# Prologue staging of the transposed PEER keys through DRAM, the first key load, and the order of Exp and projection copies in the tail step

A Trainium2 kernel in raw Bass, reviewed for correctness before it was run.

## The reference

~~~python
import math
import jax
import jax.numpy as jnp
from jax import lax
import numpy as np
D_MODEL = 1024
BATCH = 1
SEQ = 512
DEPTH = 2
MIX_WIDTH = D_MODEL
GDN_HEADS = 4
GDN_DK = D_MODEL // 8
GDN_DV = D_MODEL // 8
GDN_CONV = 4
GDN_CHUNK = 64
GDN_QK = GDN_HEADS * GDN_DK
GDN_V = GDN_HEADS * GDN_DV
SC_WIDTH = D_MODEL // 4
SC_CONV = 3
DIFF_HEADS = 4
DIFF_DV = D_MODEL // 16
DIFF_DQK = DIFF_DV // 2
DIFF_QK = DIFF_HEADS * 2 * DIFF_DQK
DIFF_V = DIFF_HEADS * DIFF_DV
ATTN_BLOCK = 128
REL_BUCKETS = 32
REL_MAX_DIST = 128
PEER_HEADS = 8
PEER_KEYS = 128
PEER_EXPERTS = PEER_KEYS * PEER_KEYS
PEER_TOPK = 16
PEER_DKEY = D_MODEL // 4
PEER_BLOCK = 128
EPS = 1e-6
IN_SPLITS = (GDN_QK, GDN_QK, GDN_V, GDN_V, GDN_HEADS, GDN_HEADS,
             SC_WIDTH, SC_WIDTH, SC_WIDTH,
             DIFF_QK, DIFF_QK, DIFF_V)
IN_WIDTH = 2 * GDN_QK + 2 * GDN_V + 2 * GDN_HEADS + 3 * SC_WIDTH + 2 * DIFF_QK + DIFF_V
kernel_name = 'hybrid_gdn_shortconv_diffattn_peer'
def rms_norm(x, gain):
    xf = x.astype(jnp.float32)
    y = xf * lax.rsqrt(jnp.mean(xf * xf, axis=-1, keepdims=True) + EPS)
    return (y * gain.astype(jnp.float32)).astype(x.dtype)
def l2_norm(x):
    xf = x.astype(jnp.float32)
    return (xf * lax.rsqrt(jnp.sum(xf * xf, axis=-1, keepdims=True) + EPS)).astype(x.dtype)
def causal_depthwise_conv(x, w):
    width, ch = w.shape
    return lax.conv_general_dilated(
        x, w[:, None, :].astype(x.dtype), window_strides=(1,), padding=[(width - 1, 0)],
        dimension_numbers=('NWC', 'WIO', 'NWC'), feature_group_count=ch)
def gated_delta_rule(q, k, v, g, beta):
    b, s, h, dk = q.shape
    dv = v.shape[-1]
    nc = s // GDN_CHUNK
    f32 = jnp.float32
    def chunks(t):
        t = t.reshape((b, nc, GDN_CHUNK, h) + t.shape[3:])
        return jnp.moveaxis(t, (1, 3), (0, 2))
    qc = chunks(q.astype(f32) * (dk ** -0.5))
    kc = chunks(k.astype(f32))
    vc = chunks(v.astype(f32))
    gc = jnp.cumsum(chunks(g.astype(f32)), axis=-1)
    bc = chunks(beta.astype(f32))
    idx = jnp.arange(GDN_CHUNK)
    tril = idx[:, None] >= idx[None, :]
    strict = idx[:, None] > idx[None, :]
    decay = jnp.exp(jnp.where(tril, gc[..., :, None] - gc[..., None, :], -jnp.inf))
    kb = kc * bc[..., None]
    vb = vc * bc[..., None]
    lower = jnp.where(strict, jnp.einsum('nbhid,nbhjd->nbhij', kb, kc) * decay, 0.0)
    eye = jnp.eye(GDN_CHUNK, dtype=f32)
    tmat = lax.linalg.triangular_solve(eye + lower, jnp.broadcast_to(eye, lower.shape),
                                       left_side=True, lower=True, unit_diagonal=True)
    u = jnp.einsum('nbhij,nbhjd->nbhid', tmat, vb)
    w = jnp.einsum('nbhij,nbhjd->nbhid', tmat, kb * jnp.exp(gc)[..., None])
    qk_intra = jnp.where(tril, jnp.einsum('nbhid,nbhjd->nbhij', qc, kc) * decay, 0.0)
    def step(state, inp):
        q_i, k_i, u_i, w_i, g_i, a_i = inp
        v_new = u_i - jnp.einsum('bhcd,bhde->bhce', w_i, state)
        o = (jnp.einsum('bhcd,bhde->bhce', q_i * jnp.exp(g_i)[..., None], state)
             + jnp.einsum('bhij,bhje->bhie', a_i, v_new))
        g_last = g_i[..., -1]
        state = (state * jnp.exp(g_last)[..., None, None]
                 + jnp.einsum('bhcd,bhce->bhde', k_i * jnp.exp(g_last[..., None] - g_i)[..., None], v_new))
        return state, o
    state0 = jnp.zeros((b, h, dk, dv), f32)
    _, o = lax.scan(step, state0, (qc, kc, u, w, gc, qk_intra))
    return jnp.moveaxis(o, (0, 2), (1, 3)).reshape(b, s, h, dv)
def gdn_mixer(q, k, v, z, b_logit, a_logit, conv_w, a_log, dt_bias, out_norm):
    bsz, s, _ = q.shape
    dt = q.dtype
    qkv = jax.nn.silu(causal_depthwise_conv(jnp.concatenate([q, k, v], axis=-1), conv_w))
    q, k, v = jnp.split(qkv, [GDN_QK, 2 * GDN_QK], axis=-1)
    q = l2_norm(q.reshape(bsz, s, GDN_HEADS, GDN_DK))
    k = l2_norm(k.reshape(bsz, s, GDN_HEADS, GDN_DK))
    v = v.reshape(bsz, s, GDN_HEADS, GDN_DV)
    beta = jax.nn.sigmoid(b_logit.astype(jnp.float32))
    g = -jnp.exp(a_log.astype(jnp.float32)) * jax.nn.softplus(a_logit.astype(jnp.float32) + dt_bias.astype(jnp.float32))
    o = gated_delta_rule(q, k, v, g, beta)
    o = rms_norm(o, out_norm) * jax.nn.silu(z.reshape(bsz, s, GDN_HEADS, GDN_DV).astype(jnp.float32))
    return o.reshape(bsz, s, GDN_V).astype(dt)
def short_conv_mixer(gate_b, gate_c, hx, conv_w):
    return gate_b * causal_depthwise_conv(gate_c * hx, conv_w)
def rel_bucket(rel):
    max_exact = REL_BUCKETS // 2
    n = jnp.maximum(rel, 0)
    large = max_exact + (jnp.log(jnp.maximum(n, max_exact).astype(jnp.float32) / max_exact)
                         / math.log(REL_MAX_DIST / max_exact) * (REL_BUCKETS - max_exact)).astype(jnp.int32)
    large = jnp.minimum(large, REL_BUCKETS - 1)
    return jnp.where(n < max_exact, n, large)
def diff_attention(q, k, v, q_gain, k_gain, lam_params, subln, rel_bias, lambda_init):
    bsz, s, _ = q.shape
    f32 = jnp.float32
    q = rms_norm(q.reshape(bsz, s, DIFF_HEADS, 2, DIFF_DQK), q_gain) * (DIFF_DQK ** -0.5)
    k = rms_norm(k.reshape(bsz, s, DIFF_HEADS, 2, DIFF_DQK), k_gain)
    v = v.reshape(bsz, s, DIFF_HEADS, DIFF_DV)
    lp = lam_params.astype(f32)
    lam = jnp.exp(jnp.sum(lp[0] * lp[1])) - jnp.exp(jnp.sum(lp[2] * lp[3])) + lambda_init
    nqb = s // ATTN_BLOCK
    qb = q.reshape(bsz, nqb, ATTN_BLOCK, DIFF_HEADS, 2, DIFF_DQK).transpose(1, 0, 3, 4, 2, 5)
    kt = k.transpose(0, 2, 3, 1, 4)
    vt = v.transpose(0, 2, 1, 3)
    k_pos = jnp.arange(s)
    def block(args):
        q_blk, i = args
        q_pos = i * ATTN_BLOCK + jnp.arange(ATTN_BLOCK)
        rel = q_pos[:, None] - k_pos[None, :]
        bias = jnp.moveaxis(rel_bias[rel_bucket(rel)], -1, 0).astype(f32)
        logits = jnp.einsum('bhmqd,bhmkd->bhmqk', q_blk, kt).astype(f32) + bias[None, :, None]
        logits = jnp.where(rel >= 0, logits, -jnp.inf)
        p = jax.nn.softmax(logits, axis=-1)
        attn = p[:, :, 0] - lam * p[:, :, 1]
        return jnp.einsum('bhqk,bhkd->bhqd', attn.astype(vt.dtype), vt)
    o = lax.map(block, (qb, jnp.arange(nqb)))
    o = o.transpose(1, 0, 3, 2, 4).reshape(bsz, s, DIFF_HEADS, DIFF_DV)
    o = rms_norm(o, subln) * (1.0 - lambda_init)
    return o.reshape(bsz, s, DIFF_V)
def peer_ffn(x, w_q, sub_keys, u_tab, v_tab):
    bsz, s, d = x.shape
    t = bsz * s
    xf = x.reshape(t, d)
    q = (xf @ w_q).reshape(t, PEER_HEADS, 2, PEER_DKEY // 2)
    scores = jnp.einsum('thpd,hpnd->thpn', q, sub_keys).astype(jnp.float32)
    s_top, i_top = lax.top_k(scores, PEER_TOPK)
    cand = (s_top[:, :, 0, :, None] + s_top[:, :, 1, None, :]).reshape(t, PEER_HEADS, PEER_TOPK * PEER_TOPK)
    cand_idx = (i_top[:, :, 0, :, None] * PEER_KEYS + i_top[:, :, 1, None, :]).reshape(t, PEER_HEADS, PEER_TOPK * PEER_TOPK)
    best, pos = lax.top_k(cand, PEER_TOPK)
    expert_idx = jnp.take_along_axis(cand_idx, pos, axis=-1)
    gates = jax.nn.softmax(best, axis=-1)
    nb = t // PEER_BLOCK
    def block(args):
        x_blk, idx_blk, g_blk = args
        hid = jax.nn.gelu(jnp.einsum('td,thkd->thk', x_blk, u_tab[idx_blk]), approximate=False)
        coef = (g_blk * hid.astype(jnp.float32)).astype(x_blk.dtype)
        return jnp.einsum('thk,thkd->td', coef, v_tab[idx_blk])
    out = lax.map(block, (xf.reshape(nb, PEER_BLOCK, d),
                          expert_idx.reshape(nb, PEER_BLOCK, PEER_HEADS, PEER_TOPK),
                          gates.reshape(nb, PEER_BLOCK, PEER_HEADS, PEER_TOPK)))
    return out.reshape(bsz, s, d)
def setup_inputs(seed: int = 0) -> dict:
    key = jax.random.key(seed)
    ks = jax.random.split(key, 20)
    f32 = jnp.float32
    def nrm(k, shape, scale):
        return jax.random.normal(k, shape, f32) * scale
    dt = jnp.exp(jax.random.uniform(ks[6], (DEPTH, GDN_HEADS), f32, math.log(1e-3), math.log(1e-1)))
    return {
        'x': nrm(ks[0], (BATCH, SEQ, D_MODEL), 1.0),
        'rel_bias': nrm(ks[1], (REL_BUCKETS, DIFF_HEADS), 0.5),
        'attn_norm': 1.0 + nrm(ks[2], (DEPTH, D_MODEL), 0.02),
        'w_in': nrm(ks[3], (DEPTH, D_MODEL, IN_WIDTH), D_MODEL ** -0.5),
        'gdn_conv': nrm(ks[4], (DEPTH, GDN_CONV, 2 * GDN_QK + GDN_V), GDN_CONV ** -0.5),
        'gdn_a_log': jnp.log(jax.random.uniform(ks[5], (DEPTH, GDN_HEADS), f32, 1.0, 16.0)),
        'gdn_dt_bias': dt + jnp.log(-jnp.expm1(-dt)),
        'gdn_out_norm': 1.0 + nrm(ks[7], (DEPTH, GDN_DV), 0.02),
        'sc_conv': nrm(ks[8], (DEPTH, SC_CONV, SC_WIDTH), SC_CONV ** -0.5),
        'diff_q_norm': 1.0 + nrm(ks[9], (DEPTH, DIFF_DQK), 0.02),
        'diff_k_norm': 1.0 + nrm(ks[10], (DEPTH, DIFF_DQK), 0.02),
        'diff_lambda': nrm(ks[11], (DEPTH, 4, DIFF_DQK), 0.1),
        'diff_subln': 1.0 + nrm(ks[12], (DEPTH, DIFF_DV), 0.02),
        'w_out': nrm(ks[13], (DEPTH, MIX_WIDTH, D_MODEL), MIX_WIDTH ** -0.5),
        'ffn_norm': 1.0 + nrm(ks[14], (DEPTH, D_MODEL), 0.02),
        'peer_wq': nrm(ks[15], (DEPTH, D_MODEL, PEER_HEADS * PEER_DKEY), D_MODEL ** -0.5),
        'peer_keys': nrm(ks[16], (DEPTH, PEER_HEADS, 2, PEER_KEYS, PEER_DKEY // 2), (PEER_DKEY // 2) ** -0.5),
        'peer_u': nrm(ks[17], (DEPTH, PEER_EXPERTS, D_MODEL), D_MODEL ** -0.5),
        'peer_v': nrm(ks[18], (DEPTH, PEER_EXPERTS, D_MODEL), 0.25),
    }
def reference(x, rel_bias, attn_norm, w_in, gdn_conv, gdn_a_log, gdn_dt_bias, gdn_out_norm,
              sc_conv, diff_q_norm, diff_k_norm, diff_lambda, diff_subln, w_out, ffn_norm,
              peer_wq, peer_keys, peer_u, peer_v):
    offsets = np.cumsum(IN_SPLITS)[:-1].tolist()
    h = x
    for l in range(DEPTH):
        lambda_init = 0.8 - 0.6 * math.exp(-0.3 * l)
        n = rms_norm(h, attn_norm[l])
        proj = n @ w_in[l]
        gq, gk, gv, gz, gb, ga, sb, sc, sh, dq, dk, dv = jnp.split(proj, offsets, axis=-1)
        y_gdn = gdn_mixer(gq, gk, gv, gz, gb, ga, gdn_conv[l], gdn_a_log[l], gdn_dt_bias[l], gdn_out_norm[l])
        y_sc = short_conv_mixer(sb, sc, sh, sc_conv[l])
        y_diff = diff_attention(dq, dk, dv, diff_q_norm[l], diff_k_norm[l], diff_lambda[l],
                                diff_subln[l], rel_bias, lambda_init)
        mixed = jnp.concatenate([y_gdn.astype(h.dtype), y_sc.astype(h.dtype), y_diff.astype(h.dtype)], axis=-1)
        h = h + mixed @ w_out[l]
        h = h + peer_ffn(rms_norm(h, ffn_norm[l]), peer_wq[l], peer_keys[l], peer_u[l], peer_v[l])
    return h
_drawn_inputs = setup_inputs
def setup_inputs(seed=0):
    import zlib
    import numpy as np
    out = dict(_drawn_inputs(seed))
    spreads = {}
    factors = {'gdn_out_norm': 3.085, 'diff_q_norm': 3.234, 'diff_k_norm': 3.213, 'diff_subln': 3.407}
    for name, (base, spread) in spreads.items():
        noise = np.random.default_rng([zlib.crc32(name.encode()), seed]).standard_normal(out[name].shape)
        drawn = base * np.exp(spread * noise) if base else spread * noise
        out[name] = jnp.asarray(drawn.astype(out[name].dtype))
    for name, factor in factors.items():
        out[name] = (out[name] * factor).astype(out[name].dtype)
    return out
~~~

## The kernel before

This version passed the check below.

Parts that the change does not touch are left out, as marked.

~~~python
import math
from contextlib import ExitStack
import concourse.bass as bass
import numpy as np
from concourse import mybir
P = 128
D = 1024
SEQ = 512
DEPTH = 2
TILES = SEQ // P
PAIRS = DEPTH * TILES
KC = D // P
EPS = 1e-6
GH = 4
TAPS = 4
SC_TAPS = 3
IN_W = 3592
C_Z, C_B, C_A, C_SC, C_DQ, C_DV = 1536, 2048, 2052, 2056, 2824, 3336
BLK = IN_W // 8
BUCKETS = 32
MASK_ROW = BUCKETS
ROWS_OH = 64
MASKED = -1e30
GW = 1024
STRIP = 512
STRIP_IN = 640
EXPERTS = 16384
TOPK = 16
PH = 8
K = PH * TOPK
UNIT = 4
HALF = K // 2
NV = HALF // UNIT
SLOTS = 15
HELD = (('wq', 0, 0), ('wq', 0, 2), ('wq', 0, 4), ('wq', 0, 6), ('wq', 1, 0), ('wq', 1, 2), ('wq', 1, 4), ('wq', 1, 6))
LEVELS = 7
WSLOTS = 4
PG, PA, P_CW, P_SW, P_ON, P_QG, P_SUB, P_NA, P_DT, P_LAM = 0, 1024, 1032, 1080, 1086, 1214, 1278, 1342, 1346, 1350
P_W = 1351
MODE = ("solo", "follow") + ("lead", "follow") * 3
FRONT = {0: (0,), 2: (2, 3), 4: (4, 5), 6: (6, 7)}
BACK = {0: (1,)}
TAILS = {t: (t,) for t in range(PAIRS)}
# ... lines 44 to 47 left out
WIDE = 2
PIECES = 8
PIECE = KC // PIECES * WIDE * 512
OUT_ORDER = (4, 5, 0, 1, 2, 3, 6, 7)
# ... lines 52 to 93 left out
BANKS = 4
WEIGHTS = [(t, kind, g, who) for t in range(PAIRS) for kind, g, who in weights_of(t)]
FIRST_ITEM = {(kind, g, k): PIECES * i for i, (t, kind, g, who) in enumerate(WEIGHTS) for k in who}
PRODUCT = {banks_of(kind, g, who)[-1]: PIECES * i + PIECES for i, (t, kind, g, who) in enumerate(WEIGHTS)}
HELD_AT = {}
# ... lines 99 to 102 left out
EARLY = 5 * PIECES
# ... lines 104 to 118 left out
LOADS, ARRIVES = buffers()
ALL_BANKS = [n for t in range(PAIRS) for n in order_of_banks(t)]
BANK = {n: (i % BANKS, i // BANKS + 1) for i, n in enumerate(ALL_BANKS)}
FIRST_OUT = banks_of("op", 0, TAILS[0])
BANK.update({"ba.0": (BANKS + 1, 1), FIRST_OUT[0]: (BANKS, 1), FIRST_OUT[1]: (BANKS + 1, 2)})
FULL = {}
# ... lines 125 to 128 left out
TIMES = {"mx_ready": LEVELS, "eg_ready": 3, "gate_arg": 2, "g_ready": 2, "lg_ready": 8, "exp_ready": 8, "attn_ready": 4,
# ... lines 130 to 132 left out
SELECT = ""
PLAN = {
# ... lines 135 to 153 left out
                out[t].append((where, kind, n[kind] // per_tile[kind], n[kind] % per_tile[kind], row))
                n[kind] += 1
                row += {"U": 1, "V": UNIT}.get(kind, 0)
    assert all(n[k] == PAIRS * per_tile[k] for k in n), n
    return out
ORDER = schedule()
ROWS = [(kind, k, n) for t in ORDER for _, kind, k, n, _ in ORDER[t] for _ in range({"U": 1, "V": UNIT}.get(kind, 0))]
OUTPUT_AT = {"lg0": (0, 1, 2, 3), "y": (4, 5), "pv0": (6,), "pv1": (7,), "pv3": (8, 9, 10, 11)}
STRIPS_AT = {"kbT": 0, "X0": 1, "D1": 2, "D2": 3}
STRIPS_BACK = {"X0": 0, "L1": 1, "L2": 2, "L3": 3}
KEYS_AT = {"L4": (0,), "D4": (1,), "D5": (2,), "D6": (3,), "wT": (4,), "nm": (5, 6, 7)}
KEYS_BACK = {"L6": (0, 1), "wT": (2,), "vn": (3,), "y": (4,), "mT": (5, 6, 7)}
QUARTER = P // UNIT
WBUFS = 4
AHEAD = 2
def build(nc, x, rel_bias, attn_norm, w_in, gdn_conv, gdn_a_log, gdn_dt_bias, gdn_out_norm, sc_conv, diff_q_norm,
          diff_k_norm, diff_lambda, diff_subln, w_out, ffn_norm, peer_wq, peer_keys, peer_u, peer_v,
          bucket_onehot, out, strip_scr, keys_scr, par_scr, proj_scr):
    f32, i32, u32 = mybir.dt.float32, mybir.dt.int32, mybir.dt.uint32
    ALU = mybir.AluOpType
    ACT = mybir.ActivationFunctionType
    AX = mybir.AxisListType.X
    ctx = ExitStack()
    with ctx:
        def sb(name, cols, dt=f32):
            return ctx.enter_context(nc.sbuf_tensor(name, [P, cols], dt))
        def sem(name):
            return ctx.enter_context(nc.semaphore(name))
        hbuf = sb("hbuf", TILES * D)
        ring = sb("ring", SLOTS * D)
        held = sb("held", len(HELD) * PIECE)
        par1, lam2, taps, sctaps, keys_in = ring[:, 0:P_W], ring[:, 2368:2624], ring[:, 2688:4224], ring[:, 4224:4480], ring[:, 4480:8576]
        bucket_of, bias_of, bias_wide, sketch, keys_out = ring[:, 8576:9600], ring[:, 9600:9604], ring[:, 9664:10176], ring[:, 10240:10896], ring[:, 11008:15104]
        sT_first, xs_first, gates_w, gates_in = ring[:, 1408:2176], ring[:, 2176:2436], ring[:, 15104:15168], ring[:, 15168:15176]
        gbc_first, ya_first, yb_first = ring[:, 2688:3200], ring[:, 3200:3456], ring[:, 3456:3712]
        wring = sb("wring", WSLOTS * PIECE)
        nT = sb("nT", D)
        n2A = sb("n2A", D)
        proj, projB = sb("proj", IN_W), sb("projB", IN_W)
        par = sb("par", P_W)
        state = sb("state", GH * P)
        strip = sb("strip", 4 * STRIP)
        keyT = sb("keyT", 2 * SEQ)
        vcache = sb("vcache", TILES * 256)
        ident = sb("ident", P)
        triu = sb("triu", P)
        ones = sb("ones", P)
        depth = sb("depth", P)
        stack = sb("stack", QUARTER)
        wv = sb("wv", WBUFS * UNIT * QUARTER)
        idxU, idxR = (sb("idxU0", K, i32), sb("idxU1", K, i32)), sb("idxR", K, i32)
        gateU = (sb("gateU0", K), sb("gateU1", K))
        hid, coefR = sb("hid", K), sb("coefR", K)
        small = sb("small", 224)
        ar = sb("arena", 4096)
        work = [ctx.enter_context(nc.psum_tensor(f"work{b}", [P, 512], f32)) for b in range(BANKS)]
        accs = ctx.enter_context(nc.psum_tensor("accs", [P, D], f32))
        n2U = ctx.enter_context(nc.psum_tensor("n2U", [P, D], f32))
        acc = [accs[:, 512 * c:512 * c + 512] for c in range(2)]
        idle = acc + [n2U[:, 512 * c:512 * c + 512] for c in range(2)]
        work += idle[2:]
        S = {n: sem(n) for n in (
            "var_ready", "sd_ready", "h1_copied", "h2_copied", "ssq1_ready", "ssq2_ready", "normed1", "normed2",
            "conv_done", "silu_done", "gate_arg", "gate_exp", "gate_ln", "g_ready", "gc_ready",
            "eg_ready", "et_arg", "et_ready", "qk_scaled", "kb_ready", "qg_ready", "kd_ready", "mx_ready", "TT_ready",
            "at_ready", "z_silu", "y_ready", "ysc_ready", "dqk_ready", "kv_stored",
            "lg_ready", "exp_ready", "attn_ready", "yd_ready", "acc_read", "gb_sig",
            "dve_chain", "par_loaded", "keys_loaded", "gates_arg", "gates_exp", "gelu_ready", "gated", "coef_ready")}
        full = [sem(f"bank_full{b}") for b in range(BANKS + len(FIRST_OUT))]
        free = [sem(f"bank_free{b}") for b in range(BANKS + len(FIRST_OUT))]
        row_in = [sem(f"row{r}") for r in range(SLOTS)]
        idx_first = sem("idx_first")
        usedU, usedV, idx_ready, idxR_ready, blocks_ready = sem("usedU"), sem("usedV"), sem("idx_ready"), sem("idxR_ready"), sem("blocks_ready")
        wrow = [sem(f"weights{i}") for i in range(WSLOTS)]
        held_in = [sem(f"held{i}") for i in range(len(HELD))]
        w_used = sem("w_used")
        act_end, pe_end, step_go, dve_drained, drained_tick = sem("act_end"), sem("pe_end"), sem("step_go"), sem("dve_drained"), sem("pool_tick")
        out_done, out_ready = sem("out_done"), sem("out_ready")
        pro_load, pro_bias, pro_misc, pro_pool, pro_dve, pro_pe, pro_scr, pro_done = (sem(n) for n in (
            "pro_load", "pro_bias", "pro_misc", "pro_pool", "pro_dve", "pro_pe", "pro_scr", "pro_done"))
        pro_key, pro_keyT, pro_act, pro_exp, pro_lam = (sem(n) for n in ("pro_key", "pro_keyT", "pro_act", "pro_exp", "pro_lam"))
        pro_strip, pro_gain, pro_taps, pro_rest = sem("pro_strip"), sem("pro_gain"), sem("pro_taps"), sem("pro_rest")
        pro_gates = sem("pro_gates")
        pro_chain, met, pro_ffn = sem("pro_chain"), sem("steps_met"), sem("pro_ffn")
        def v3(ap, b, c):
            return ap.rearrange("p (b c) -> p b c", b=b, c=c)
        def rep(ap, axis, n):
            s = list(ap.shape)
            return ap.unsqueeze(axis).to_broadcast(s[:axis] + [n] + s[axis:])
        def layer(j):
            return j // TILES
        def cut(ap, size, i):
            return ap[:, i * size:(i + 1) * size]
        conv_x, conv_y, sT, xs = ar[:, 0:1572], ar[:, 1572:3108], ar[:, 3108:3876], ar[:, 0:260]
        sq, kb, qhT, khT, kbT, qgT = ar[:, 0:1024], ar[:, 1024:1536], ar[:, 1536:2048], ar[:, 2048:2560], ar[:, 2560:3072], ar[:, 3072:3584]
        mxb, tm, mxa, xm, lt, et = ar[:, 0:512], ar[:, 512:1024], qhT, khT, kbT, ar[:, 3584:4096]
        ttm = proj[:, 0:512]
        gbc, nwT, vnew, osb = proj[:, 0:512], mxb, xm, mxa
        qn, kn, vb = proj[:, 0:512], proj[:, 512:1024], proj[:, 1024:1536]
        nTk = n2A[:]
        lgs, aTs, qTa, dsq = ar[:, 2048:4096], ar[:, 0:1024], n2A[:, 0:256], n2A[:, 256:768]
        od, odsq = proj[:, 0:256], proj[:, 256:512]
        keysT, qTp, cand, onehot, junk = ar[:, 0:2048], ar[:, 2048:4096], ar[:, 0:2048], ar[:, 2048:4096], nT[:]
        def best_of(k):
            return raw(k)[:, 2816:2944]
        second = projB[:, 0:D]
        ssq, var, sd, rstd = small[:, 0:16], small[:, 16:32], small[:, 32:48], small[:, 48:64]
        beta, xa, g, ga1, ga2 = small[:, 64:68], small[:, 68:72], small[:, 72:76], small[:, 76:80], small[:, 80:84]
        gc, gl, eg, egl, ed, gdif = small[:, 84:88], small[:, 88:92], small[:, 92:96], small[:, 96:100], small[:, 100:104], small[:, 104:108]
        lmax, lneg, lsum, lrec = small[:, 108:116], small[:, 116:124], small[:, 124:132], small[:, 132:140]
        lcoef, gsum = small[:, 140:144], small[:, 146:154]
        grec = small[:, 154:162]
        hist, shist, iota16, spare = small[:, 162:198], small[:, 198:202], small[:, 202:218], small[:, 218:220]
        w_in_d = w_in.rearrange("l (k p) n -> l p k n", p=P)
        w_out_d = w_out.rearrange("l (k p) n -> l p k n", p=P)
        wq_d = peer_wq.rearrange("l (k p) n -> l p k n", p=P)
        uT = peer_u.rearrange("l e d -> (l e) d")
        vT = peer_v.rearrange("l e d -> (l e) d")
        def wslot(i, n):
            deep, b = KC // PIECES, ARRIVES[i][0]
            buf = cut(wring, PIECE, b) if b < WSLOTS else cut(held, PIECE, b - WSLOTS)
            return buf[:, 0:deep * n].rearrange("p (k n) -> p k n", k=deep)
        def piece_in(i):
            b, count = ARRIVES[i]
            return (wrow + held_in)[b], count
        def steps(step):
            for t in range(PAIRS):
                step(t)
            step(PAIRS)
        def raw(k):
            return (proj, projB)[k % 2]
        def n2(k):
            return n2A
        def mixed(k, piece):
            kc = OUT_ORDER[piece]
            return nT[:, kc * P:(kc + 1) * P]
        def normed(k, kc):
            return nT[:, kc * P:(kc + 1) * P]
        def par_of(l):
            return (par[:], par1)[l]
        def halves(ap, c):
            return ap[:, HALF * c:HALF * c + HALF].rearrange("p (j q) -> p q j", q=UNIT)
        def quarter(i):
            return slice(QUARTER * i, QUARTER * i + QUARTER)
        def columns(c, o):
            return slice(HALF * c + NV * o, HALF * c + NV * o + NV)
        def row_count(row):
            return 16 * (row // SLOTS + 1)
        def first_columns(k, c):
            return k == 0 and c == 0
        def keys_wide(k):
            return P * (k % TILES + 1)
        block = ctx.enter_context(nc.Block())
        @block.sync
        def _(sp):
            h3, x3 = hbuf[:].rearrange("p (t d) -> p t d", t=TILES), x[0].rearrange("(t p) d -> p t d", p=P)
            sp.dma_start(h3[:, 0:1], x3[:, 0:1]).then_inc(pro_load, 16)
            sp.dma_start(par[:, PA:PA + KC], attn_norm[0].rearrange("(k p) -> p k", p=P), allow_slow_non_contiguous=True).then_inc(pro_gain, 16)
            sp.dma_start(bucket_of[0:ROWS_OH], bucket_onehot).then_inc(pro_bias, 16)
            sp.dma_start(bias_of[0:BUCKETS], rel_bias).then_inc(pro_bias, 16)
            def tables():
                sp.wait_ge(pro_act, 8)
                for h in range(4):
                    sp.dma_start(strip_scr[h][:, 0:STRIP_IN], keys_out[:, h * GW:h * GW + STRIP_IN]).then_inc(pro_scr, 16)
                sp.wait_ge(pro_scr, 16 * 4)
                for h in range(4):
                    src = strip_scr[h].rearrange("p n -> (p n)")[127:127 + P * (GW - 1)].rearrange("(p n) -> p n", n=GW - 1)[:, 0:STRIP]
                    sp.dma_start(strip[:, h * STRIP:(h + 1) * STRIP], src).then_inc(pro_strip, 16)
                sp.wait_ge(pro_done, 1)
                sp.wait_ge(pro_ffn, 32)
                sp.dma_start(par_scr[1], par1).then_inc(pro_scr, 16)
            for i in range(PIECES * len(WEIGHTS)):
                t, kind, g, who = WEIGHTS[i // PIECES]
                k0 = OUT_ORDER[i % PIECES] if kind == "op" else i % PIECES
                if i == 4 * PIECES:
                    sp.dma_start(v3(keys_in, 32, P), peer_keys.rearrange("l h p n d -> n (l h p) d")).then_inc(pro_key, 16)
                    sp.dma_start(h3[:, 1:TILES], x3[:, 1:TILES]).then_inc(pro_rest, 16)
                if i == EARLY:
                    tables()
                if i not in LOADS:
                    continue
                b, last = LOADS[i]
                if last is not None:
                    sp.wait_ge(w_used, last + 1)
                src, n = {"pj": (w_in_d, WIDE * BLK), "op": (w_out_d, WIDE * 512), "wq": (wq_d, WIDE * 512)}[kind]
                sp.dma_start(wslot(i, n), src[layer(who[0]):layer(who[0]) + 1, :, k0:k0 + KC // PIECES, n * g:n * g + n].rearrange("o p k n -> p (o k) n")
                             ).then_inc((wrow + held_in)[b], 16)
            out_d = out[0].rearrange("(t p) d -> p t d", p=P)
            sp.wait_ge(out_ready, 1)
            sp.dma_start(out_d[:, 0:TILES - 1], h3[:, 0:TILES - 1]).then_inc(out_done, 16)
            sp.wait_ge(out_ready, 2)
            sp.dma_start(out_d[:, TILES - 1:TILES], h3[:, TILES - 1:TILES]).then_inc(out_done, 16)
            sp.wait_ge(out_done, 32)
        @block.gpsimd
        def _(pool):
            n = [0]
            def link(ins):
                n[0] += 1
                ins.then_inc(pro_pool, 1)
                pool.wait_ge(pro_pool, n[0])
            link(nc.gpsimd.memset(spare, 0.0))
            link(nc.gpsimd.memset(ident[:], 0.0))
            link(nc.gpsimd.affine_select(out=ident[:], in_=ident[:], compare_op=ALU.not_equal, fill=1.0, base=0, pattern=[[-1, P]], channel_multiplier=1))
            link(nc.gpsimd.memset(ones[:], 1.0))
            link(nc.gpsimd.affine_select(out=triu[:], in_=ones[:], compare_op=ALU.is_ge, fill=0.0, base=0, pattern=[[1, P]], channel_multiplier=-1))
            link(nc.gpsimd.affine_select(out=sketch[:, 0:128], in_=ones[:], compare_op=ALU.is_gt, fill=0.0, base=0, pattern=[[1, P]], channel_multiplier=-1))
            link(nc.gpsimd.iota(sketch[:, 128:256].bitcast(i32), [[1, P]], base=0, channel_multiplier=0))
            link(nc.gpsimd.iota(sketch[:, 256:384].bitcast(i32), [[0, P]], base=0, channel_multiplier=1))
            link(nc.gpsimd.iota(sketch[:, 640:656].bitcast(i32), [[1, TOPK]], base=0, channel_multiplier=0))
            link(nc.gpsimd.memset(keyT[:], 0.0))
            link(nc.gpsimd.memset(vcache[:], 0.0))
            link(nc.gpsimd.memset(state[:], 0.0))
            link(nc.gpsimd.memset(hist, 0.0))
            link(nc.gpsimd.memset(shist, 0.0))
            for l in range(DEPTH):
                if l:
                    pool.dma_start(par_of(l)[:, PA:PA + KC], attn_norm[l].rearrange("(k p) -> p k", p=P), allow_slow_non_contiguous=True).then_inc(pro_misc, 16)
                for d, src in ((P_ON, gdn_out_norm[l]), (P_QG, diff_q_norm[l]), (P_QG + 32, diff_k_norm[l]), (P_SUB, diff_subln[l]),
                               (P_NA, gdn_a_log[l]), (P_DT, gdn_dt_bias[l])):
                    w = src.shape[0]
                    pool.dma_start(par_of(l)[:, d:d + w], src.partition_broadcast(P)).then_inc(pro_misc, 16)
                pool.dma_start(lam2[:, l * P:l * P + P], diff_lambda[l].rearrange("a b -> (a b)").partition_broadcast(P)).then_inc(pro_misc, 16)
                if l == 0:
                    pool.dma_start(taps[0:8], gdn_conv.rearrange("l t c -> (l t) c")).then_inc(pro_misc, 16)
                    pool.dma_start(sctaps[0:6], sc_conv.rearrange("l t c -> (l t) c")).then_inc(pro_misc, 16)
            pool.wait_ge(pro_done, 1)
            for l in range(DEPTH):
                pool.dma_start(par_of(l)[:, PG:PG + D], ffn_norm[l].partition_broadcast(P)).then_inc(pro_ffn, 16)
            seen = {"U": 0, "V": 0}
            def slot_free(row):
                if row < SLOTS:
                    return
                kind, k, n = ROWS[row - SLOTS]
                done = {"U": K, "V": 2 * NV}[kind] * k + n + 1
                if seen[kind] >= done:
                    return
                seen[kind] = done
                pool.wait_ge({"U": usedU, "V": usedV}[kind], done)
            def gather(table, idx, row):
                s = row % SLOTS
                nc.gpsimd.indirect_dma_start(ring[:, s * D:(s + 1) * D], None, table, bass.IndirectOffsetOnAxis(ap=idx, axis=0)).then_inc(row_in[s], 16)
            def step(t):
                for _, kind, k, n, row in ORDER[t]:
                    if kind == "U":
                        early = first_columns(k, n // HALF)
                        if early and n == 0:
                            pool.wait_ge(idx_first, 1)
                        if n % HALF == (HALF // 2 if early else 0):
                            pool.wait_ge(idx_ready, nth("idx_ready", k, n // HALF + 1))
                        slot_free(row)
                        gather(uT, idxU[k % 2][:, n:n + 1], row)
                    if kind == "V":
                        if n % NV == 0:
                            pool.wait_ge(idxR_ready, nth("idxR_ready", k, n // NV + 1))
# ... lines 408 to 412 left out
        def _(act):
# ... lines 414 to 521 left out
                            o = ((h % 2) * 2 + m) * 512
                            nc.scalar.activation(lgs[:, o:o + wide], lgs[:, o:o + wide], ACT.Exp, bias=lneg[:, 2 * h + m:2 * h + m + 1],
                                                 accum_out=lsum[:, 2 * h + m:2 * h + m + 1]).then_inc(S["exp_ready"], 1)
                        if h:
                            mix(f"at{h}")
                            empty(f"aT{h-1}.{k}", aTs[:, 512 * ((h - 1) % 2):512 * ((h - 1) % 2) + wide], wide)
                            empty(f"pv{h-1}.{k}", od[:, 64 * (h - 1):64 * h], 64, scale=lrec[:, 2 * h - 2:2 * h - 1])
                    empty(f"aT3.{k}", aTs[:, 512:512 + wide], wide)
                    table(ACT.Sqrt)
                    empty(f"pv3.{k}", od[:, 192:256], 64, scale=lrec[:, 6:7])
                    mix("pv3")
                    root(4)
                    empty(f"zT.{k}", nT[:, 768:1024], 256)
                if t == 0:
                    proj_out(0)
                    empty("ba.0", gates_in, 8)
                    exps()
                    act.wait_ge(S["gate_arg"], 1)
                    nc.scalar.activation(ga1, ga1, ACT.Exp).then_inc(S["gate_exp"], 1)
                    act.wait_ge(S["gate_arg"], 2)
                    nc.scalar.activation(ga2, ga1, ACT.Ln).then_inc(S["gate_ln"], 1)
                    nc.scalar.activation(beta, gates_in[:, 0:4], ACT.Sigmoid).then_inc(S["gb_sig"], 1)
                    proj_out(1)
                    decays()
                    turned_in()
                    decay_exps()
                    table(ACT.Silu)
                    silus()
                    proj_out(2)
                    b, o = BANK[f"pj4.{k}"]
                    act.wait_ge(free[b], o)
                    silu_z()
                    for i in range(2):
                        got(f"cN{i}.{k}", proj[:, 512 * i:512 * i + 512])
                    table(ACT.Sqrt)
                    root(8)
                    proj_out(3)
                    got(f"cN2.{k}", proj[:, 1024:1536])
                    got(f"qhT.{k}", qhT)
                    got(f"khT.{k}", khT)
                    got(f"kbT.{k}", kbT)
                    got(f"sT0.{k}", sT_first[:, 0:512])
                    empty(f"sT1.{k}", sT_first[:, 512:768], 256)
                    levels()
                    return
                proj_out(0)
                proj_out(1)
                turned_in()
                mix("xT")
                proj_out(2)
                act.wait_ge(S["gate_arg"], nth("gate_arg", k))
                nc.scalar.activation(beta, X[:, C_B:C_B + 4], ACT.Sigmoid).then_inc(S["gb_sig"], 1)
                nc.scalar.activation(ga1, ga1, ACT.Exp).then_inc(S["gate_exp"], 1)
                act.wait_ge(S["gate_arg"], nth("gate_arg", k, 2))
                nc.scalar.activation(ga2, ga1, ACT.Ln).then_inc(S["gate_ln"], 1)
                silus()
                silu_z()
                proj_out(3)
                got(f"sT0.{k}", sT[:, 0:512])
                empty(f"sT1.{k}", sT[:, 512:768], 256)
                mix("conv")
                decays()
                decay_exps()
                for i in range(3):
                    got(f"cN{i}.{k}", proj[:, 512 * i:512 * i + 512])
                mix("cN")
                root(8)
                mix("kbT")
                got(f"qhT.{k}", qhT)
                got(f"khT.{k}", khT)
                got(f"kbT.{k}", kbT)
                if not opens(k):
                    got(f"qgT.{k}", qgT)
                levels()
            turns = [0]
            def stage_t(t, mix):
                tails = TAILS[t]
                mix("op0")
                mix("op1")
                act.wait_ge(w_used, PRODUCT[f"op1.{tails[-1]}"])
                def keys_load():
                    act.dma_start(keysT, keys_scr[layer(t):layer(t) + 1].rearrange("o p n -> p (o n)")).then_inc(S["keys_loaded"], 16)
                if t:
                    keys_load()
                mix("nm")
                for k in tails:
                    act.wait_ge(S["h2_copied"], nth("h2_copied", k))
                    nc.scalar.activation(junk, n2(k)[:], ACT.Square, accum_out=ssq[:, 0:1]).then_inc(S["ssq2_ready"], 1)
                    root(1)
                if t == 0:
                    prepare("mT")
                    act.wait_ge(pro_keyT, 8)
                    for l in range(DEPTH):
                        act.dma_start(keys_scr[l], keys_out[:, 2048 * l:2048 * l + 2048]).then_inc(pro_scr, 16)
                for k in tails:
                    for i in range(2):
                        got(f"mT{i}.{k}", nT[:, 512 * i:512 * i + 512])
                for k in back_of(t):
                    act.wait_ge(pro_rest, 16)
                    first_norm(k, hbuf[:, k * D:(k + 1) * D], projB[:, 0:D])
                    act.wait_ge(S["normed1"], nth("normed1", k))
                if t == 0:
                    act.wait_ge(pro_scr, 16 * 7)
                    keys_load()
                for part in score_parts(t):
                    for g in groups_of(part):
                        for i in part:
                            if i in blocks_of(g):
                                mix(f"wq{i}")
                        for k in tails:
                            for i in part:
                                if i in blocks_of(g):
                                    got(f"wq{i}.{k}", raw(k)[:, 512 * i:512 * i + 512])
                    for k in tails:
                        for i in part:
                            got(f"qT{i}.{k}", qTp[:, 512 * i:512 * i + 512])
                        for i in part:
                            got(f"sc{i}.{k}", raw(k)[:, 512 * i:512 * i + 512])
                mix("sc")
                def second_out(g):
                    for f in back_of(t):
                        for b in blocks_of(g):
                            empty(f"pj{b}.{f}", raw(f)[:, b * BLK:(b + 1) * BLK], BLK)
                for f in back_of(t):
                    for i in range(2):
                        got_normed(f"nT{i}.{f}", nT[:, 512 * i:512 * i + 512], i)
                if t == TILES - 1:
                    act.wait_ge(S["normed2"], nth("normed2", t))
                    act.dma_start(par[:], par_scr[1:2].rearrange("o p n -> p (o n)")).then_inc(S["par_loaded"], 16)
                for k in tails:
                    r = "rs"[len(tails) > 1 and k == tails[-1]]
                    for c in range(2):
                        for i in range(8):
                            mix(f"{r}{11 * c + i}")
                        second_out(2 * c)
                        act.wait_ge(S["gates_arg"], nth("gates_arg", k, c + 1))
                        b = best_of(k)[:, HALF * c:HALF * c + HALF]
                        nc.scalar.activation(b, b, ACT.Exp).then_inc(S["gates_exp"], 1)
                        for i in range(8, 11):
                            mix(f"{r}{11 * c + i}")
                        second_out(2 * c + 1)
            def by_quarter(dst, src, c):
                for q in range(UNIT):
                    for o in range(UNIT):
                        ins = nc.scalar.activation(halves(dst, c)[quarter(o), q, :], src[quarter(q), columns(c, o)], ACT.Copy)
                return ins
            def row_numbers(k, c):
                if k:
                    act.wait_ge(usedV, 2 * NV * (k - 1) + NV * (c + 1))
                act.wait_ge(idx_ready, nth("idx_ready", k, c + 1))
                by_quarter(idxR[:], idxU[k % 2], c).then_inc(idxR_ready, 1)
            def coefs(k, c):
                act.wait_ge(S["gated"], nth("gated", k, c + 1))
                by_quarter(coefR[:], hid, c).then_inc(S["coef_ready"], 1)
            def gelu(k, c):
                act.wait_ge(usedU, K * k + HALF * (c + 1))
                h = hid[:, HALF * c:HALF * c + HALF]
                nc.scalar.activation(h, h, ACT.Gelu).then_inc(S["gelu_ready"], 1)
            def exps():
                act.wait_ge(pro_misc, 16 * 17)
                for l in range(DEPTH):
                    na = par_of(l)[:, P_NA:P_NA + 4]
                    nc.scalar.activation(na, na, ACT.Exp).then_inc(pro_exp, 1)
                act.wait_ge(pro_lam, 1)
                nc.scalar.activation(small[:, 0:4], small[:, 0:4], ACT.Exp).then_inc(pro_exp, 1)
            def strips_out(h):
                for i in (2 * h, 2 * h + 1):
                    n = (512, STRIP_IN - 512)[i % 2]
                    act.wait_ge(pro_pe, i + 1)
                    nc.scalar.activation(keys_out[:, 512 * i:512 * i + n], idle[i % 4][:, 0:n], ACT.Copy).then_inc(pro_act, 1)
            def keys_back(i):
                if i == 0:
                    act.wait_ge(pro_scr, 16 * 4)
                act.wait_ge(pro_pe, 9 + i)
                nc.scalar.activation(keys_out[:, 512 * i:512 * i + 512], acc[i % 2], ACT.Copy).then_inc(pro_keyT, 1)
            def prepare(name):
                if name in STRIPS_BACK:
                    strips_out(STRIPS_BACK[name])
                for i in KEYS_BACK.get(name, ()):
                    keys_back(i)
            def table(function):
                nc.scalar.activation(spare[:, 1:2], spare[:, 0:1], function)
            act.dma_start(v3(gates_w, KC, 8), w_in_d[0:1, :, :, C_B:C_B + 8].rearrange("o p k n -> p (o k) n")).then_inc(pro_gates, 16)
            act.wait_ge(pro_pool, 1)
            table(ACT.Square)
            act.drain().then_inc(act_end, 1)
            act.wait_ge(step_go, 1)
            act.sem_inc(met, 1)
            def step(t):
                def mix(name):
                    if t == 0:
                        prepare(name)
                    for where, kind, k, n, _ in ORDER[t]:
                        if where != name:
                            continue
                        if kind == "V":
                            blocks_to(k, n)
                        if kind == "G":
                            gelu(k, n)
                        if kind == "R":
                            row_numbers(k, n)
                        if kind == "C":
                            coefs(k, n)
                if t == PAIRS:
                    mix("end")
                    return
                front(t, mix)
                stage_a(t, mix)
                if TAILS[t]:
                    stage_t(t, mix)
            steps(step)
        @block.tensor
        def _(pe):
            def fill(name):
                b, o = BANK[name]
                if o > 1:
                    pe.wait_ge(free[b], o - 1)
                return work[b]
            def filled(name, ins):
                ins.then_inc(full[BANK[name][0]], 1)
            def out_of(name):
# ... lines 743 to 998 left out
            def gate_columns():
                pe.wait_ge(pro_gates, 16)
                w = fill("ba.0")
                for kc in range(KC):
# ... lines 1003 to 1023 left out
            def key_columns(i):
# ... lines 1025 to 1027 left out
                if i >= 2:
                    pe.wait_ge(pro_keyT, i - 1)
                for a in range(4):
                    b = 4 * i + a
# ... lines 1032 to 1075 left out
        def _(dve):
            count = {}
            V = nc.vector
# ... lines 1079 to 1478 left out
            def prepare():
# ... lines 1480 to 1491 left out
                dve.wait_ge(pro_misc, 16 * 17)
                for l in range(DEPTH):
                    dl = lam2[:, l * P:(l + 1) * P]
                    for i in range(2):
# ... lines 1496 to 1498 left out
                dve.wait_ge(pro_taps, 1)
                for l in range(DEPTH):
                    pl = par_of(l)
                    plink(V.tensor_copy(v3(pl[:, P_CW:P_CW + 48], 12, TAPS), v3(accs[:, 0:96], 12, 8)[:, :, TAPS * l:TAPS * l + TAPS]))
# ... lines 1503 to 1508 left out
                dve.wait_ge(pro_exp, 3)
                for l in range(DEPTH):
                    pl = par_of(l)
                    init = 0.8 - 0.6 * math.exp(-0.3 * l)
# ... lines 1513 to 1522 left out
_INS = ["x", "rel_bias", "attn_norm", "w_in", "gdn_conv", "gdn_a_log", "gdn_dt_bias", "gdn_out_norm", "sc_conv", "diff_q_norm",
# ... lines 1524 to 1535 left out
def kernel(**inputs):
# ... lines 1537 to 1542 left out
    for name in _INS + ["bucket_onehot"]:
        a = _np.ascontiguousarray(inputs[name] if name in inputs else _bucket_onehot())
        arrays[f"in_{name}"] = a
        args.append(nc.dram_tensor(f"in_{name}", a.shape, _mybir.dt.from_np(a.dtype), kind="ExternalInput").ap())
    args.append(nc.dram_tensor("out_0", (1, SEQ, D), _mybir.dt.float32, kind="ExternalOutput").ap())
    args.append(nc.dram_tensor("strip_scr", (4, P, GW), _mybir.dt.float32).ap())
    args.append(nc.dram_tensor("keys_scr", (DEPTH, P, 2048), _mybir.dt.float32).ap())
    args.append(nc.dram_tensor("par_scr", (DEPTH, P, P_W), _mybir.dt.float32).ap())
    args.append(nc.dram_tensor("proj_scr", (P, IN_W), _mybir.dt.float32).ap())
# ... lines 1552 to 1555 left out
~~~

## The change

The layer-0 half of the transposed PEER keys is now stored to `keys_scr[0]` from the sync queue as soon as its four blocks are copied out of PSUM, under its own semaphore `pro_keys0`. The first tile's key load can then be issued at the same early point as for every other tile, instead of waiting for both layers to be stored. Only layer 1 is still stored by ScalarE. In the selection loop, the gate Exp of the first half is also issued ahead of the copies of the next tile's projection, so that VectorE gets its gates sooner.

~~~diff
--- before.py
+++ after.py
@@ -232,9 +232,9 @@
         pro_load, pro_bias, pro_misc, pro_pool, pro_dve, pro_pe, pro_scr, pro_done = (sem(n) for n in (
             "pro_load", "pro_bias", "pro_misc", "pro_pool", "pro_dve", "pro_pe", "pro_scr", "pro_done"))
         pro_key, pro_keyT, pro_act, pro_exp, pro_lam = (sem(n) for n in ("pro_key", "pro_keyT", "pro_act", "pro_exp", "pro_lam"))
         pro_strip, pro_gain, pro_taps, pro_rest = sem("pro_strip"), sem("pro_gain"), sem("pro_taps"), sem("pro_rest")
-        pro_gates = sem("pro_gates")
+        pro_gates, pro_keys0 = sem("pro_gates"), sem("pro_keys0")
         pro_chain, met, pro_ffn = sem("pro_chain"), sem("steps_met"), sem("pro_ffn")
         def v3(ap, b, c):
             return ap.rearrange("p (b c) -> p b c", b=b, c=c)
         def rep(ap, axis, n):
@@ -321,8 +321,10 @@
                     sp.dma_start(strip[:, h * STRIP:(h + 1) * STRIP], src).then_inc(pro_strip, 16)
                 sp.wait_ge(pro_done, 1)
                 sp.wait_ge(pro_ffn, 32)
                 sp.dma_start(par_scr[1], par1).then_inc(pro_scr, 16)
+                sp.wait_ge(pro_keyT, 4)
+                sp.dma_start(keys_scr[0], keys_out[:, 0:2048]).then_inc(pro_keys0, 16)
             for i in range(PIECES * len(WEIGHTS)):
                 t, kind, g, who = WEIGHTS[i // PIECES]
                 k0 = OUT_ORDER[i % PIECES] if kind == "op" else i % PIECES
                 if i == 4 * PIECES:
@@ -600,30 +602,29 @@
                 mix("op1")
                 act.wait_ge(w_used, PRODUCT[f"op1.{tails[-1]}"])
                 def keys_load():
                     act.dma_start(keysT, keys_scr[layer(t):layer(t) + 1].rearrange("o p n -> p (o n)")).then_inc(S["keys_loaded"], 16)
-                if t:
-                    keys_load()
+                if t == 0:
+                    act.wait_ge(pro_keys0, 16)
+                keys_load()
                 mix("nm")
                 for k in tails:
                     act.wait_ge(S["h2_copied"], nth("h2_copied", k))
                     nc.scalar.activation(junk, n2(k)[:], ACT.Square, accum_out=ssq[:, 0:1]).then_inc(S["ssq2_ready"], 1)
                     root(1)
                 if t == 0:
                     prepare("mT")
                     act.wait_ge(pro_keyT, 8)
-                    for l in range(DEPTH):
-                        act.dma_start(keys_scr[l], keys_out[:, 2048 * l:2048 * l + 2048]).then_inc(pro_scr, 16)
+                    act.dma_start(keys_scr[1], keys_out[:, 2048:4096]).then_inc(pro_scr, 16)
                 for k in tails:
                     for i in range(2):
                         got(f"mT{i}.{k}", nT[:, 512 * i:512 * i + 512])
                 for k in back_of(t):
                     act.wait_ge(pro_rest, 16)
                     first_norm(k, hbuf[:, k * D:(k + 1) * D], projB[:, 0:D])
                     act.wait_ge(S["normed1"], nth("normed1", k))
                 if t == 0:
-                    act.wait_ge(pro_scr, 16 * 7)
-                    keys_load()
+                    act.wait_ge(pro_scr, 16 * 6)
                 for part in score_parts(t):
                     for g in groups_of(part):
                         for i in part:
                             if i in blocks_of(g):
@@ -652,12 +653,15 @@
                     r = "rs"[len(tails) > 1 and k == tails[-1]]
                     for c in range(2):
                         for i in range(8):
                             mix(f"{r}{11 * c + i}")
-                        second_out(2 * c)
+                        if c:
+                            second_out(2)
                         act.wait_ge(S["gates_arg"], nth("gates_arg", k, c + 1))
                         b = best_of(k)[:, HALF * c:HALF * c + HALF]
                         nc.scalar.activation(b, b, ACT.Exp).then_inc(S["gates_exp"], 1)
+                        if c == 0:
+                            second_out(0)
                         for i in range(8, 11):
                             mix(f"{r}{11 * c + i}")
                         second_out(2 * c + 1)
             def by_quarter(dst, src, c):
~~~

## The check

The check is the build for the chip, then a run in the instruction-level simulator with its race detector on. The run must end, and the outputs must be finite and agree with the reference within bounds. The ways it can end:

A. it passes
B. a data race: two accesses to the same memory (SBUF, PSUM or DRAM) that nothing orders, a PSUM bank conflict among them
C. a semaphore race: a wait that different increments can meet, or an increment or clear that is not ordered with a wait and can change what the wait sees
D. deadlock or hang: instructions wait on each other for ever, whether the build finds the cycle, the simulator stops, or the run times out
E. NaN or inf turns up in an output or on the way
F. wrong values: finite, but they differ from the reference by more than the check allows
G. a read of memory that was never written or still holds another tile's data, or an access out of bounds
H. the build refuses the kernel: no space, an operand or instruction that the hardware rules do not allow, or a check of the builder such as low-precision accumulation
I. the chip stops the program with an error

## The review, before the run

**Store of `keys_scr[0]`.**
- `keys_back(i)` writes `keys_out[:, 512*i:512*i+512]` and increments `pro_keyT` once, in ScalarE order. A count of 4 therefore means columns 0:2048 are written.
- `peer_keys` is loaded as `(l h p)`, 32 blocks of 128. Layer 0 is 16 blocks, which is 2048 columns. The split is right.
- Blocks 4 to 7 write columns 2048:4096, disjoint from the store in flight.
- The earlier strip contents of `keys_out` are protected by `act.wait_ge(pro_scr, 16 * 4)` in `keys_back(0)`.

**Can SP block for ever on `sp.wait_ge(pro_keyT, 4)`?**
- Count 4 comes at `"vn"` of tile 0 (`KEYS_BACK`: L6 gives 0 and 1, wT gives 2, vn gives 3).
- SP reaches `tables()` at piece 40. By then four projection groups (32 pieces) and the output weights (8 pieces) are issued.
- `keys_back(0)` at L6 already needed the strip stores made in `tables()`. SP therefore got there before L6 in the passing version too.
- Pieces from 40 on belong to `wq` and later products. Nothing up to `"vn"` consumes them.
- `key_columns(3)` at D6 needs only `pro_keyT` ≥ 2, and `keys_in` is issued at piece 32. No cycle appears; the `wq` loads merely start later.

**`pro_scr` counts.** Before: 4 strips + `par_scr` + 2 key stores = 7×16. Now: 4 + 1 + 1 = 6×16, and the wait reads `16 * 6`. The wait for `16 * 4` cannot be met early by `par_scr`, because SP itself waits for 64 first. The wait for 96 needs every increment, so mixing SP and ScalarE increments is harmless. A hidden wait for 112 would hang, but none is visible.

**Read of `keys_scr`.** At t=0, `act.wait_ge(pro_keys0, 16)` precedes `keys_load()`. Tiles 1 to 3 follow on the same engine. Tiles 4 to 7 read layer 1, covered by the wait for 96 during t=0. `keys_loaded` still gets 16 per tile.

**Ring reuse.** `keys_out` lies in ring slots 10 to 14, which gathers overwrite. ScalarE passes both waits before it copies scores out. VectorE's selection, `idx_first` and the first gather follow from that, so both stores have finished reading.

**Arena target of the earlier load.** `keysT` is `ar[:, 0:2048]`, shared with `aTs`, `mxb`, `tm`, `kb` and `osb`.
- The load sits behind `act.wait_ge(w_used, PRODUCT[...op1...])`. TensorE finishes that product only after reading all eight mixed pieces, including the attention ones.
- That covers the PE reads of `aTs` and `nwT`, and VectorE's reads of `osb` before `y_ready`.
- Later tiles already load at this point behind the same wait.
- For t=0 the special buffers (`sT_first`, `xs_first`, `ya_first`) live in the ring.
- What now runs while the load is in flight uses other memory: Square into `nT`, the mT copies into `nT`, `keys_back(5..7)` into the ring, and `first_norm` into `projB`.

**Exp before `second_out(0)`.** `back_of` is non-empty only at t=0.
- Exp works on `proj[:, 2816:2880]` (k=0). The copies write `projB` (f=1), so there is no overlap.
- Banks `pj0.1` and `pj1.1` stay full until `gates_arg` reaches its first count. With four rotating banks, TensorE can still fill two more.
- A hang needs VectorE to depend, before that `gates_arg`, on a PE result queued behind `pj4.1`. Scores are already out, and selection reads `raw(0)`. The early U dot products could need `n2U`; its fill belongs with the norm stage, ahead of the projections, but that code is not shown.

**Numerics and legality.** Same values, same instructions. One more semaphore makes roughly 119, under the 256 on the core, of which some are reserved.

The least trusted place is the Exp moved ahead of `second_out(0)`, because PE and VectorE order there is hidden. The early `keysT` load comes next.

Chances: A 0.84, B 0.05, C 0.01, D 0.05, E 0.01, F 0.02, G 0.01, H 0.01, I 0.00.

Forecast: A

## The result

The version passed the check. It also gave the right result on a Trainium2 chip.

## An earlier try

An earlier version of this change failed with a data race:

~~~text
RaceCondition: Single-core race (core 0)
WRITE(ring) without proper synchronization with prior op READ(ring) that updates pro_scr to 96, but this WRITE only waited on pro_scr >= 80. Both are SDMA packets (numbered per (queue, engine) ring, over the whole run, in the order their producers registered them): prior is packets on HWDGE queue of Activation (qActDynamicHW) engines 0,1,2,3,4,5,6,7,8,9,10,11,12,13,14,15 (#2 on engine 0); current is packets on SWDGE queue 0 (qPoolDynamic) engines 0,1,2,3,4,5,6,7,8,9,10,11,12,13,14,15 (#31 on engine 0): different DMA queues, and nothing but a waited semaphore orders packets across queues. Remed [cut]
Prior Instruction I-8373 : ACT DMACopy wait:S[pro_keyT]>=8 out=[dt.float32@keys_scr_set+262144:[[2048, 128], [1, 2048]]] in=[dt.float32@ring_set+13056:[[15360, 128], [1, 2048]]] queue=qActDynamicHW mode=Copy oob_is_err=True cce_op=AluOpType.bypass single_packet=False ant_dge_precooked=True  update:S[pro_scr]+=16
[cut]
~~~

From that version to this one:

~~~diff
--- before.py
+++ after.py
@@ -599,37 +599,37 @@
             def stage_t(t, mix):
                 tails = TAILS[t]
                 mix("op0")
                 mix("op1")
                 act.wait_ge(w_used, PRODUCT[f"op1.{tails[-1]}"])
                 def keys_load():
                     act.dma_start(keysT, keys_scr[layer(t):layer(t) + 1].rearrange("o p n -> p (o n)")).then_inc(S["keys_loaded"], 16)
                 if t == 0:
                     act.wait_ge(pro_keys0, 16)
-                if t == TILES:
-                    act.wait_ge(pro_scr, 16 * 6)
                 keys_load()
                 mix("nm")
                 for k in tails:
                     act.wait_ge(S["h2_copied"], nth("h2_copied", k))
                     nc.scalar.activation(junk, n2(k)[:], ACT.Square, accum_out=ssq[:, 0:1]).then_inc(S["ssq2_ready"], 1)
                     root(1)
                 if t == 0:
                     prepare("mT")
                     act.wait_ge(pro_keyT, 8)
                     act.dma_start(keys_scr[1], keys_out[:, 2048:4096]).then_inc(pro_scr, 16)
                 for k in tails:
                     for i in range(2):
                         got(f"mT{i}.{k}", nT[:, 512 * i:512 * i + 512])
                 for k in back_of(t):
                     act.wait_ge(pro_rest, 16)
                     first_norm(k, hbuf[:, k * D:(k + 1) * D], projB[:, 0:D])
                     act.wait_ge(S["normed1"], nth("normed1", k))
+                if t == 0:
+                    act.wait_ge(pro_scr, 16 * 6)
                 for part in score_parts(t):
                     for g in groups_of(part):
                         for i in part:
                             if i in blocks_of(g):
                                 mix(f"wq{i}")
                         for k in tails:
                             for i in part:
                                 if i in blocks_of(g):
                                     got(f"wq{i}.{k}", raw(k)[:, 512 * i:512 * i + 512])
~~~

## Which parts matter

Each of these was run through the same check:

- the change without its part at lines 325 to 325 (from `for i in range(PIECES * len(WEIGHTS)):`) of the kernel before: deadlocked ("DeadlockException: Deadlock detected! / simulate(): machine quiescent with 16 timeline(s) still parked — deadlock: /   core 0 I-12022: parked on DeviceAcquire { device: Engine { engine: PE, component: WAIT_STAGE }, role: OTHER, parts: DeviceParts { mask: 65535, mode: 0 } }")
- the change without its part at lines 614 to 615 (from `for l in range(DEPTH):`) of the kernel before: failed with a semaphore race ("SemaphoreRace: Activation (I-8385) waits for semaphore $203 pro_scr >= 96, which can be met by Activation (I-8373) (incremented it to 96) and also by Activation (I-8374) (incremented it to 112): on hardware the wait may pass after either.")

## Why

The change splits one staging path in two. SP now stores `keys_scr[0]` and counts it on `pro_keys0`; ScalarE stores only `keys_scr[1]` and counts it on `pro_scr`. Five places had to stay right.

**Source of the layer-1 store.** `keys_out` is `ring[:, 11008:15104]`, and ring slots are 1024 columns wide. The layer-1 half is columns 13056 to 15104, in slots 12 to 14, which gathers later overwrite.

What holds the gathers back is `act.wait_ge(pro_scr, 16 * 6)`, placed at t == 0 after the norm and ahead of the score copies. ScalarE cannot copy scores out until the store has finished reading. The path from scores to the first gather runs through lines that are left out.

The earlier try decides this point, since it differs only in that wait. There the wait stood at `if t == TILES:`, ahead of the first load of `keys_scr[1]`. That guarded the DRAM reader but not the next writer of the source. The detector named the Pool write to `ring` against the read with `in=[dt.float32@ring_set+13056`, where 13056 is 11008 + 2048. The final version moves the wait back to tile 0, where it guards both: later loads of layer 1 follow it on the same engine.

**Count on `pro_scr`.** There are four strip stores, one `par_scr` store and one key store, so the total is 96 and the wait needs every increment. With the old two-store loop kept, ScalarE raised the semaphore to 96 and then to 112. The wait for 96 could then be met by either store, and the run failed with a semaphore race. The lower threshold and the removed store belong together.

**Source and read of `keys_scr[0]`.** `sp.wait_ge(pro_keyT, 4)` follows four in-order copies of 512 columns, which fill `keys_out[:, 0:2048]`. `act.wait_ge(pro_keys0, 16)` precedes the load at t == 0, so the DRAM bytes have landed and the source has been read. A threshold of 3 would let the store read an unfinished quarter (not run).

The SP insertion is the only producer of `pro_keys0`. Without it ScalarE, in `stage_t` after `mix("op1")`, reaches a wait that nothing increments. TensorE goes on until it needs something from ScalarE. The run deadlocked; its printed line shows a parked PE instruction, which fits a victim of that wait, but the exact PE wait is not shown.

SP's new wait causes no cycle. It comes in `tables()` at piece 40, after the loads of the first five products, and ScalarE's `keys_back(0)` to `keys_back(3)` need no later weights.

**Early load into `keysT`.** `ar[:, 0:2048]` is shared with attention and delta-rule buffers. The load stands behind `act.wait_ge(w_used, PRODUCT[f"op1.{tails[-1]}"])`, the same guard that later tiles already used. The detector found no race.

**Exp ahead of `second_out(0)`.** The Exp that moved touches `proj[:, 2816:2880]`, while the copies fill `projB`. Two banks stay full a little longer, and the run ended without a hang.

The evidence does not settle which lines carry the order from the score copies to the first gather. Nor does it show where the 80 named in the message comes from: no printed line waits for that value. The Exp move and the early load have no runs with them left out, and no timing is shown.

## On a chip

This version also gave the right result on a Trainium2 chip, so the pass was confirmed there; how many chip runs were made is not shown. The Trainium skill's page "DMA: Bandwidth & Descriptors" says that only the full completion count shows that a DMA's data has landed, and the key stores are waited on in that way, at 16 on `pro_keys0` and at the full total of 96 on `pro_scr`. Whether the change saves time on the chip rests on nothing shown.

## The review in hindsight

The forecast was right. The step that decided it was the ring paragraph: "ScalarE passes both waits before it copies scores out. VectorE's selection, `idx_first` and the first gather follow from that, so both stores have finished reading." The earlier try, with that wait moved to tile 4, failed exactly there. The count of `pro_scr` as 4 + 1 + 1 was the other decisive step, and the run with the old loop kept confirms that the threshold and the stores must match.

The ranking was not put to the test. The review put least trust in the Exp moved ahead of `second_out(0)` and then in the early `keysT` load. No run left either of these out. The runs show a thin margin elsewhere: with the one wait moved away from t == 0, the layer-1 store raced with a Pool write to the ring. The review used that wait both as cover for reading `keys_scr` at tiles 4 to 7 and, in the ring paragraph, as what keeps the gathers behind the stores; its closing list of doubts did not name it.

## What to carry to other kernels

When a wait on a store's completion is moved, list what it guards, at least the reader of the destination and the next writer of the source. Moving it to the reader alone left the gathers free to overwrite the ring while the store still read it. When one of several stores leaves a shared semaphore, change the threshold and the increments together: with the old store kept, a wait for 96 could be met by two different increments. When a new semaphore is added, check that its only producer is really issued, since the run without it deadlocked.
